# A change to a kernel

A Trainium2 kernel in raw Bass. Each change is traced through the code before it is run; then its result is given, and at the end why.

## The inputs

From the reference program:

~~~python
D_MODEL = 1024
BATCH = 1
SEQ = 256
DEPTH = 2
GRID_W = 64
CTX_LEN = 256
ATTN_HEADS = 4
ATTN_HEAD_DIM = 64
ATTN_V_DIM = 2 * ATTN_HEAD_DIM
ATTN_WIDTH = ATTN_HEADS * ATTN_V_DIM
CONV_WIDTH = D_MODEL // 4
CONV_K = 3
POOL_WIDTH = D_MODEL // 4
POOL_WINDOWS = (2, 4, 8, 16)
POOL_GROUPS = len(POOL_WINDOWS)
POOL_GROUP_DIM = POOL_WIDTH // POOL_GROUPS
MIX_WIDTH = ATTN_WIDTH + CONV_WIDTH + POOL_WIDTH
D_FF = 2816
ROPE_BASE = 10000.0
Q_BLOCK = 128
N_MOD = 9
EPS = 1e-6
COL_SIZES = (ATTN_WIDTH, ATTN_WIDTH, ATTN_WIDTH, CONV_WIDTH, CONV_WIDTH, CONV_WIDTH, POOL_WIDTH)
COL_SPLITS = tuple(int(v) for v in np.cumsum(COL_SIZES)[:-1])
IN_COLS = sum(COL_SIZES)
kernel_name = "hymba_diffattn_conv_pool_macaron_dit"
_drawn_inputs = setup_inputs
def setup_inputs(seed: int = 0) -> dict:
    key = jax.random.key(seed)
    ks = jax.random.split(key, 20)
    def n(k, shape, s):
        return jax.random.normal(k, shape, jnp.float32) * s
    return {
        "x": n(ks[0], (BATCH, SEQ, D_MODEL), 1.0),
        "c": n(ks[1], (BATCH, D_MODEL), 1.0),
        "ctx": n(ks[2], (BATCH, CTX_LEN, D_MODEL), 1.0),
        "c_ctx": n(ks[3], (D_MODEL,), 1.0),
        "norm_w": 1.0 + n(ks[4], (DEPTH, 3, D_MODEL), 0.1),
        "w_mod": n(ks[5], (DEPTH, D_MODEL, N_MOD * D_MODEL), 0.5 * D_MODEL ** -0.5),
        "b_mod": n(ks[6], (DEPTH, N_MOD * D_MODEL), 0.02),
        "ffn1_w_gu": n(ks[7], (DEPTH, D_MODEL, 2 * D_FF), D_MODEL ** -0.5),
        "ffn1_w_down": n(ks[8], (DEPTH, D_FF, D_MODEL), D_FF ** -0.5),
        "ffn2_w_gu": n(ks[9], (DEPTH, D_MODEL, 2 * D_FF), D_MODEL ** -0.5),
        "ffn2_w_down": n(ks[10], (DEPTH, D_FF, D_MODEL), D_FF ** -0.5),
        "w_in": n(ks[11], (DEPTH, D_MODEL, IN_COLS), D_MODEL ** -0.5),
        "w_out": n(ks[12], (DEPTH, MIX_WIDTH, D_MODEL), MIX_WIDTH ** -0.5),
        "q_norm_w": 1.0 + n(ks[13], (DEPTH, ATTN_HEAD_DIM), 0.1),
        "k_norm_w": 1.0 + n(ks[14], (DEPTH, ATTN_HEAD_DIM), 0.1),
        "lambda_qk": n(ks[15], (DEPTH, 4, ATTN_HEAD_DIM), 0.1),
        "subln_w": 1.0 + n(ks[16], (DEPTH, ATTN_V_DIM), 0.1),
        "conv_w": n(ks[17], (DEPTH, CONV_K, CONV_WIDTH), CONV_K ** -0.5),
        "pool_w": n(ks[18], (DEPTH, POOL_GROUPS, POOL_GROUP_DIM, POOL_GROUP_DIM), POOL_GROUP_DIM ** -0.5),
        "pool_scale": 1.0 + n(ks[19], (DEPTH, POOL_WIDTH), 0.1),
    }
def setup_inputs(seed=0):
    import zlib
    import numpy as np
    out = dict(_drawn_inputs(seed))
    spreads = {}
    factors = {'q_norm_w': 5.227, 'k_norm_w': 5.438, 'lambda_qk': 8.0, 'pool_scale': 3.214}
    for name, (base, spread) in spreads.items():
        noise = np.random.default_rng([zlib.crc32(name.encode()), seed]).standard_normal(out[name].shape)
        drawn = base * np.exp(spread * noise) if base else spread * noise
        out[name] = __import__('jax').numpy.asarray(drawn.astype(out[name].dtype))
    for name, factor in factors.items():
        out[name] = (out[name] * factor).astype(out[name].dtype)
    return out
~~~

## The kernel

This version passes the check below. Parts that the changes do not touch are left out, as marked.

~~~python
import math
from contextlib import ExitStack
import numpy as np
import concourse.bass as bass
from concourse import mybir
from concourse.alu_op_type import AluOpType as ALU
F32, F32R = mybir.dt.float32, mybir.dt.float32r
ACT = mybir.ActivationFunctionType
AX = mybir.AxisListType
P = 128
D = 1024
DC = D // P
S = 256
T = 2 * S
DEPTH = 2
F_FF = 2816
FC = F_FF // P
# ... lines 18 to 27 left out
RING = 5
SPL = 4
GU = 2 * FC
DN = FC
# ... lines 32 to 35 left out
OQ = CQ + CB
# ... lines 37 to 42 left out
NB = DEPTH * PER_LAYER
HN = D // 2
PAIRS = DC // 2
KQ = DC // 2
UNITS = DEPTH * N_MOD * 2
UC = HN // P * 2
# ... lines 49 to 51 left out
START_UNITS = 4
X_PARTS = 4
WARM = 9
SPARE_BANK = 2
EARLY_MODS = 2
ROWS_BANKS, TURN_BANKS = (5, 7), (6, 3)
# ... lines 58 to 72 stand in the diff
HALVES_DN = 5
DN_BANKS = ((0, 1, 2, 3), (4, 6, 7, 5))
FIRST = 3
FIRST_BANKS = ((0, 1, 2), (0, 1, 2), (5, 6, 7), (0, 1, 2), (0, 1, 2), (0, 1, 2))
STAT_BANK = (4, 3, 4, 3, 3, 4)
OUT_BANKS = ((4, 5, 6, 7), (0, 1, 2, 3))
# ... lines 79 to 82 left out
for _name, _n in (("c", DC * 2), ("norm_w", DEPTH * 3 * DC * 2), ("b_mod", DEPTH * N_MOD * DC * 2),
                  ("eps", 1), ("sel", 2), ("ones", P),
                  ("qw", DEPTH), ("kw", DEPTH), ("subln", DEPTH), ("conv", DEPTH * 2 * 3),
                  ("pscale", DEPTH * 2),
                  ("cos", S), ("sin", S), ("rcnt", 2 * S), ("halves", P),
                  ("ident", P), ("poolw", DEPTH * 2 * P)):
# ... lines 89 to 92 left out
NLAM = DEPTH * 4 * DH
def program(nc, wstream, wmod, cols, x_t, out):
    with ExitStack() as ctx:
        def sb(name, shape, dt=F32):
            return ctx.enter_context(nc.sbuf_tensor(name, shape, dt))
        def sem(name):
            return ctx.enter_context(nc.semaphore(name))
        cb = sb("cb", [P, 2, D])
        ring = ExitStack()
        raw = ring.enter_context(nc.sbuf_tensor("raw", [P, RING, BLK], F32))
        ring.close()
# ... lines 104 to 119 left out
        qh = heads.enter_context(nc.sbuf_tensor("qh", [P, 3, T], F32R))
        kh = heads.enter_context(nc.sbuf_tensor("kh", [P, 4, T], F32R))
        heads.close()
# ... lines 123 to 126 left out
        shared_b = sb("shared_b", [P, 4 * T])
        sil = shared_b[:, 0:2 * T].rearrange("p (a t) -> p a t", a=2)
        af = shared_b[:, 2 * T:4 * T].rearrange("p (a t) -> p a t", a=2)
        lnv = shared_b[:, 0:T]
        rstd = shared_b[:, T:2 * T]
        xt = shared_b[:, 2 * T:4 * T].rearrange("p (a t) -> p a t", a=4)
        rstd_last = shared_b[:, T + S:2 * T]
        gu_last = af[:, :, S:T]
        hidden = ExitStack()
        al = hidden.enter_context(nc.sbuf_tensor("al", [P, FC * T], F32R))
        ah = hidden.enter_context(nc.sbuf_tensor("ah", [P, FC * T], F32R))
        hidden.close()
        xh_last = al[:, 0:DC * T].rearrange("p (c t) -> p c t", c=DC)
        xl_last = al[:, DC * T:2 * DC * T].rearrange("p (c t) -> p c t", c=DC)
        hidden_last = ah[:, 0:2 * FC * S].rearrange("p (j v t) -> p j v t", j=FC, v=2)
        rounded = ExitStack()
        hid = rounded.enter_context(nc.sbuf_tensor("hid", [P, FC * T], F32))
        tlo = rounded.enter_context(nc.sbuf_tensor("tlo", [P, 4, KQ, 2, P], F32R))
        slo = rounded.enter_context(nc.sbuf_tensor("slo", [P, 3, KQ, P], F32R))
        thi = rounded.enter_context(nc.sbuf_tensor("thi", [P, 4, KQ, 2, P], F32R))
        shi = rounded.enter_context(nc.sbuf_tensor("shi", [P, 3, KQ, P], F32R))
        rounded.close()
        sums = ExitStack()
        sums.enter_context(nc.sbuf_tensor("sums_behind", [P, FC * T], F32))
# ... lines 151 to 160 stand in the diff
        wm0 = wm0_place.enter_context(nc.sbuf_tensor("wm0", [P, DC, 2, 2 * HN], F32))
        wm0_rows = wm0_place.enter_context(nc.sbuf_tensor("wm0_rows", [P, 2, EARLY_MODS * P], F32))
        lamk = wm0_place.enter_context(nc.sbuf_tensor("lamk", [P, NLAM], F32))
        lamt = wm0_place.enter_context(nc.sbuf_tensor("lamt", [P, 2, DH], F32))
        wm0_place.close()
        heads_low = ExitStack()
        kql = heads_low.enter_context(nc.sbuf_tensor("kql", [P, 8, T], F32R))
        heads_low.close()
        kq = sb("kq", [P, 8, T])
        vt = sb("vt", [P, 4, T])
        fifth = ExitStack()
        fifth.enter_context(nc.sbuf_tensor("five", [P, 5, T], F32))
        qh_last = fifth.enter_context(nc.sbuf_tensor("qh_last", [P, T], F32R))
        fifth.close()
        cx = sb("cx", [P, 8, T])
        out_squares = ExitStack()
        osq = out_squares.enter_context(nc.sbuf_tensor("osq", [P, 2, T], F32R))
        out_squares.close()
# ... lines 179 to 183 left out
        squares = ExitStack()
        sqh = squares.enter_context(nc.sbuf_tensor("sqh", [P, 2, T], F32R))
        sql = squares.enter_context(nc.sbuf_tensor("sql", [P, 2, T], F32R))
        squares.close()
# ... lines 188 to 202 left out
        ps = ctx.enter_context(nc.psum_tensor("ps", [P, 8, T], F32))
# ... lines 204 to 212 left out
        block_done = sem("block_done")
# ... lines 214 to 237 left out
        silu_done = sem("silu_done")
        mul_done = sem("mul_done")
# ... lines 240 to 293 left out
        x_sum = sem("x_sum")
        tsum_done = sem("tsum_done")
        thi_done = sem("thi_done")
        tlo_done = sem("tlo_done")
        wsum_done = sem("wsum_done")
# ... lines 299 to 309 stand in the diff
        def kq_high(b):
            return kh[:, b, :] if b < 4 else qh[:, b - 4, :] if b < 7 else qh_last[:, :]
        def width(m):
            return T if m < 5 else S
        def normed(d):
# ... lines 315 to 365 left out
        def idle_bank(p):
            return 6 + (p // 2 + 1) % 2
        def gu_bank(f, b):
            return FIRST_BANKS[3 * (f // 2) + 2 * (f % 2)][b] if b < FIRST else b % 4
        def seven(f, j):
# ... lines 371 to 376 stand in the diff
            return 2 * PAIRS * (u - START_UNITS)
        B_win = [PER_LAYER * l + FFN for l in range(DEPTH)]
        lam_init = [0.8 - 0.6 * math.exp(-0.3 * l) for l in range(DEPTH)]
        block = ctx.enter_context(nc.Block())
        @block.sync
        def _(sp):
# ... lines 383 to 405 left out
            for n in range(RING, NB):
                sp.wait_ge(block_done, n - RING + 1)
# ... lines 408 to 413 left out
        def _(pool):
# ... lines 415 to 433 left out
            def conv_pool_low(l):
                w = ntile(l)
                for k, c in enumerate(TAIL_CHUNKS[:4]):
# ... lines 437 to 439 left out
                    pool.tensor_tensor(xl[:, c, 0:w], cx[:, c, 0:w], xh32[:, c, 0:w], ALU.subtract)\
# ... lines 441 to 449 left out
        def _(act):
            x_sums = [0]
            def split(n):
                act.wait_ge(raw_in[n % RING], 16 * (n // RING + 1))
                if n >= SPL:
                    act.wait_ge(block_done, n - SPL + 1)
                act.activation(whi[:, n % SPL, :, :].rearrange("p a b -> p (a b)"), raw[:, n % RING, :], ACT.Copy)\
# ... lines 457 to 460 left out
            def silu(f, j, n0, w):
                act.wait_ge(block_done, n0 + 2 * j + 2)
                if FC * f + j >= 2:
                    act.wait_ge(mul_done, FC * f + j - 1)
                act.activation(sil[:, j % 2, 0:w], ps[:, gu_bank(f, 2 * j), 0:w], ACT.Silu).then_inc(silu_done, 1)
# ... lines 466 to 472 stand in the diff
            def x_sums_high():
                for k in range(4):
                    act.wait_ge(tsum_done, 4 * x_sums[0] + k + 1)
                    act.activation(thi[:, k, :, :, :], t32[:, k, :, :, :], ACT.Copy).then_inc(thi_done, 1)
                x_sums[0] += 1
            def weight_sums_high(f, j, n):
                k = seventh(f, j)
                split(n)
# ... lines 481 to 499 stand in the diff
                m = 3 * l + st
# ... lines 501 to 506 stand in the diff
                        act.wait_ge(cb_in, 16)
                        act.activation(cb[:, :, :], cb[:, :, :], ACT.Silu).then_inc(cb_done, 1)
                        act.wait_ge(cols2_in, 16)
                        act.activation(halves_r[:, :], col("halves", 0, P), ACT.Copy).then_inc(halves_in, 1)
                        act.activation(ones_r[:, :], col("ones", 0, P), ACT.Copy).then_inc(ones_in, 1)
                    if seven(f, j + 1):
                        weight_sums_high(f, j + 1, n + 2)
                    if j == 3:
                        x_sums_high()
                    for c in HALVES_AT[f].get(j, ()):
                        hidden_high(f, c)
                    if seven(f, j):
# ... lines 519 to 525 stand in the diff
                for b in range(HALF):
                    split_next(n0 + GU + b)
                    for c in range(HALVES_DN + 2 * b, min(HALVES_DN + 2 * b + 2, FC)):
                        hidden_high(f, c)
                for d in range(JOINT):
                    square(m + 1, d)
# ... lines 532 to 542 left out
            def ffn_last():
                f, w = 3, S
                F0 = FC * f
                n0 = PER_LAYER + FFN + MIX
                for j in range(FC):
# ... lines 548 to 555 left out
                    act.wait_ge(block_done, n0 + 2 * j + 2)
                    if j >= 2:
                        act.wait_ge(mul_done, F0 + j - 1)
# ... lines 559 to 561 left out
                    else:
                        act.activation(low_products(j), ps[:, b:b + 2, S:T], ACT.Copy).then_inc(srow_done, 1)
                    split_next(n0 + 2 * j + 1)
                    act.wait_ge(gu_scaled, j + 1)
                    act.wait_ge(mul_done, F0 + j - 1)
                    if 2 * j < WIDE_FROM:
                        act.wait_ge(srow_done, j + 1)
                        act.activation(sil[:, j % 2, 0:w], gu_last[:, 0, :], ACT.Silu, bias=srow[:, j % 2, 0, 0:1])\
                            .then_inc(silu_done, 1)
                    else:
                        act.activation(sil[:, j % 2, 0:w], gu_last[:, 0, :], ACT.Silu).then_inc(silu_done, 1)
# ... lines 573 to 619 left out
            def mixer(l):
# ... lines 621 to 635 left out
                def head_high(b):
                    act.wait_ge(qk_ready, 8 * l + b + 1)
                    act.activation(kq_high(b)[:, 0:wid(b)], kq[:, b, 0:wid(b)], ACT.Copy).then_inc(kq_hi, 1)
                for b in range(QKB):
                    split_next(n0 + b)
                    act.wait_ge(block_done, n0 + b + 1)
                    act.activation(kq[:, b, 0:wid(b)], ps[:, b % 4, 0:wid(b)], ACT.Copy).then_inc(evac, 1)
# ... lines 643 to 674 left out
                def conv_out(j):
                    act.wait_ge(block_done, n0 + CQ + j + 1)
                    act.activation(cx[:, C_SLOTS[j], 0:w], ps[:, 6 + j % 2, 0:w], ACT.Copy).then_inc(evac, 1)
# ... lines 678 to 706 left out
                def chunk_high(k):
                    c = TAIL_CHUNKS[k]
                    act.wait_ge(y_done, 4 * l + k + 1)
                    act.activation(xh[:, c, 0:w], cx[:, c, 0:w], ACT.Copy).then_inc(ch_done, 1)
                def tile_high(t):
                    act.wait_ge(os_done, TB[l] + t + 1)
                    act.activation(xh[:, 0:H, t * P:(t + 1) * P], of[:, t, :, :], ACT.Copy).then_inc(yh_done, 1)
# ... lines 714 to 723 left out
                act.wait_ge(block_done, n0 + CQ)
                for t in sorted(range(4), key=value_copied):
                    act.activation(vt[:, t, :], ps[:, 4 + t, :], ACT.Copy).then_inc(evac, 1)
# ... lines 727 to 765 left out
                else:
                    act.wait_ge(mod_col, UNITS)
                    act.activation(xh_last[:, :, S:XW], modc[:, N_MOD + 6, :, :], ACT.Copy).then_inc(shift_hi, 1)
# ... lines 769 to 778 left out
            act.activation(cs[:, :], col("c", 0, DC * 2), ACT.Silu).then_inc(cs_done, 1)
# ... lines 780 to 821 left out
        def _(dve):
# ... lines 823 to 836 left out
            def mod_pair(u, p, junk=products):
# ... lines 838 to 842 left out
                for v in range(2 if u < X_ONLY else 1):
                    at = u * UC + 2 * p + v
# ... lines 845 to 850 left out
            def mod_columns(u0, n):
                flat = modc[:, :, :, :].rearrange("p a b c -> p (a b c)")[:, u0 * UC:(u0 + n) * UC]
                dve.tensor_tensor(flat, flat, col("b_mod", u0 * UC, n * UC), ALU.add).then_inc(mod_col, n)
            def hidden(f, j, w):
                dve.wait_ge(silu_done, FC * f + j + 1)
                dve.tensor_tensor(hid[:, j * T:j * T + w], sil[:, j % 2, 0:w], ps[:, gu_bank(f, 2 * j + 1), 0:w],
                                  ALU.mult).then_inc(mul_done, 1)
            def hidden_low(f, j):
                dve.wait_ge(ah_done, FC * f + j + 1)
                if f < 3:
                    dst = slice(j * T, (j + 1) * T)
                    dve.tensor_tensor(al[:, dst], hid[:, dst], ah[:, dst].bitcast(F32), ALU.subtract).then_inc(al_done, 1)
                    return
                dve.tensor_tensor(hidden_last[:, j, 1, :], af[:, j % 2, 0:S], hidden_last[:, j, 0, :].bitcast(F32),
                                  ALU.subtract).then_inc(al_done, 1)
            def x_whole():
                for c in range(0, DC, 2):
                    dve.tensor_tensor(x32[:, c:c + 2, :, :, :].rearrange("p c s h t -> p (c s h t)"),
                                      xh32[:, c:c + 2, :].rearrange("p c t -> p (c t)"),
                                      xl[:, c:c + 2, :].bitcast(F32).rearrange("p c t -> p (c t)"), ALU.add)\
                        .then_inc(x_sum, 1)
            def x_sums(g):
                def quarter(c, h):
                    return x32[:, c:c + KQ, :, h, :].rearrange("p c s t -> p (c s) t")
                def token_sum(i):
                    return t32[:, i, :, :, :].rearrange("p c s t -> p (c s) t")
                b11, b12, b21, b22 = quarter(0, 0), quarter(0, 1), quarter(KQ, 0), quarter(KQ, 1)
                dve.wait_ge(x_sum, 4 * g + 4)
                dve.tensor_tensor(token_sum(0), b11, b12, ALU.subtract).then_inc(tsum_done, 1)
                dve.tensor_tensor(token_sum(1), b22, b12, ALU.subtract).then_inc(tsum_done, 1)
                dve.wait_ge(tsum_done, 4 * g + 1)
                dve.scalar_tensor_tensor(token_sum(2), token_sum(0), -1.0, b22, ALU.mult, ALU.subtract)\
                    .then_inc(tsum_done, 1)
                dve.wait_ge(tsum_done, 4 * g + 3)
                dve.scalar_tensor_tensor(token_sum(3), token_sum(2), -1.0, b21, ALU.mult, ALU.subtract)\
                    .then_inc(tsum_done, 1)
            def x_sums_low(g):
                for k in range(4):
                    dve.wait_ge(thi_done, 4 * g + k + 1)
                    dve.tensor_tensor(tlo[:, k, :, :, :], t32[:, k, :, :, :], thi[:, k, :, :, :].bitcast(F32),
                                      ALU.subtract).then_inc(tlo_done, 1)
            def weight_sums(f, j, n):
                k = seventh(f, j)
# ... lines 894 to 902 stand in the diff
                dve.tensor_tensor(s32[:, 1, :], s32[:, 0, :], gate[:, 0:h], ALU.add).then_inc(wsum_done, 1)
                dve.wait_ge(wsum_done, 4 * k + 3)
# ... lines 905 to 913 stand in the diff
                return a.rearrange("p (o t) -> p o t", o=1).broadcast_to([P, 2, S])
            def pair_of(a):
# ... lines 916 to 935 stand in the diff
            def seven_mul(f, j):
                k = seventh(f, j)
                dve.wait_ge(ups_done, k + 1)
                dve.wait_ge(silu_done, FC * f + j + 1)
                dve.scalar_tensor_tensor(hid[:, j * T:(j + 1) * T], ups, -1.0, sil[:, j % 2, :], ALU.mult, ALU.mult)                    .then_inc(mul_done, 1)
# ... lines 941 to 945 left out
            def update(m, d, bank, s=None):
                for v in range(streams(m + 1)) if s is None else (s,):
                    ins = dve.scalar_tensor_tensor(h[:, d, v * S:(v + 1) * S], ps[:, bank, v * S:(v + 1) * S],
                                                   gcol[:, m, d, v:v + 1], h[:, d, v * S:(v + 1) * S],
                                                   ALU.mult, ALU.add)
                ins.then_inc(h_done, 1)
            def update_wide(m, d, bank):
                own(dve.scalar_tensor_tensor(h[:, d, 0:S], ps[:, bank, S:2 * S], gcol[:, m, d, 0:1], h[:, d, 0:S],
                                             ALU.mult, ALU.add))
                dve.scalar_tensor_tensor(h[:, d, 0:S], ps[:, bank, 0:S], gcol[:, m, d, 0:1], h[:, d, 0:S],
                                         ALU.mult, ALU.add).then_inc(h_done, 1)
            def add_square(m, d, s=None):
# ... lines 958 to 964 left out
                else:
                    dve.wait_ge(ssq_done, add_count(m, d, q) - 1)
                    dve.tensor_tensor(ssq[:, a:b], ssq[:, a:b], sq[:, d % 2, a:b], ALU.add).then_inc(ssq_done, 1)
# ... lines 968 to 998 left out
            def part(m, d, s, n):
# ... lines 1000 to 1004 left out
                elif m == 1:
                    dve.wait_ge(block_done, n - TAIL + k + 1)
                else:
                    dve.wait_ge(block_done, n)
# ... lines 1009 to 1034 left out
            def ffn(l, st):
# ... lines 1036 to 1045 left out
                for j in range(FC):
                    n = n0 + 2 * j
                    if not seven(f, j + 2) and not seven(f, j + 1):
                        split_next(n)
                    if seven(f, j + 1):
                        if not seven(f, j - 1):
                            weight_sums(f, j + 1, n + 2)
                        dve.wait_ge(wsum_done, 4 * seventh(f, j + 1) + 4)
# ... lines 1054 to 1064 left out
                    mods(MODS_GU[f].get(j, 0))
                    if f == 0 and j == 1:
                        dve.wait_ge(lam_in, 16)
                        lambda_sums()
                    if seven(f, j):
                        seven_begin(f, j)
                        seven_end(f, j)
                        if seven(f, j + 2):
                            weight_sums(f, j + 2, n + 4)
# ... lines 1074 to 1080 stand in the diff
                nd = n0 + GU
                for b in range(HALF):
                    if b < HALF - 1:
                        split_next(nd + b)
                    for c in range(HALVES_DN + 2 * b, min(HALVES_DN + 2 * b + 2, FC)):
                        hidden_low(f, c)
                    mods(MODS_DN[f].get(b, 0), shared_b[:, 2 * T:4 * T])
# ... lines 1088 to 1092 left out
                dve.wait_ge(block_done, nd + HALF)
# ... lines 1094 to 1099 left out
                for b in range(HALF - TAIL):
                    split_next(nd + b)
                    mods(MODS_DN[f].get(HALF + b, 0), shared_b[:, 2 * T:4 * T])
# ... lines 1103 to 1108 left out
                dve.wait_ge(block_done, nd + HALF - TAIL)
# ... lines 1110 to 1112 left out
            def low_last(d):
                dve.wait_ge(ha_hi, d + 1)
                dve.scalar_tensor_tensor(xl_last[:, d, 0:S], h[:, d, 0:S], acol[:, 5, d, 0:1],
                                         xh_last[:, d, 0:S].bitcast(F32), ALU.mult, ALU.subtract).then_inc(ha_lo, 1)
            def ffn_last():
# ... lines 1118 to 1122 left out
                for j in range(FC):
# ... lines 1124 to 1135 left out
                    else:
                        dve.tensor_tensor(gu_last, ps[:, b:b + 2, 0:S], low_products(j), ALU.add).then_inc(gu_scaled, 1)
                    split_next(n0 + 2 * j + 1)
                    for d in normed_at(j):
                        dve.wait_ge(xn_hi, d + 1)
                        dve.scalar_tensor_tensor(xh[:, d, S:T], normed(d), modc[:, N_MOD + 6, d, 0:1],
                                                 xh[:, d, 0:S].bitcast(F32), ALU.add, ALU.subtract).then_inc(xn_lo, 1)
                    dve.wait_ge(gu_scaled, j + 1)
                    dve.wait_ge(silu_done, F0 + j + 1)
                    if 2 * j < WIDE_FROM:
                        dve.scalar_tensor_tensor(af[:, j % 2, 0:w], gu_last[:, 1, :], srow[:, j % 2, 1, 0:1],
                                                 sil[:, j % 2, 0:w], ALU.add, ALU.mult).then_inc(mul_done, 1)
                    else:
                        dve.tensor_tensor(af[:, j % 2, 0:w], gu_last[:, 1, :], sil[:, j % 2, 0:w], ALU.mult)\
                            .then_inc(mul_done, 1)
# ... lines 1151 to 1154 left out
                dve.wait_ge(block_done, nd + HALF)
# ... lines 1156 to 1160 left out
                for d in range(JOINT, DC):
                    if d < DC - 1:
                        dve.wait_ge(part_done, PART0[m] + d - JOINT + 1)
                    else:
                        dve.wait_ge(block_done, nd + HALF)
# ... lines 1166 to 1202 left out
            def pool_end(l, c):
                ns = ntile(l) // S
                u = cx[:, 6 + c, 0:ns * S].rearrange("p (s t) -> p s t", t=S)
                dve.tensor_tensor(u, cy[:, 0:ns, :], u, ALU.subtract).then_inc(pooled_done, 1)
# ... lines 1207 to 1214 left out
            def rope(l, b):
# ... lines 1216 to 1224 left out
                dve.tensor_tensor(kq[:, b, 0:S], kq[:, b, 0:S], rot[:, :], ALU.add).then_inc(qk_ready, 1)
            def head_low(l, b):
                wb = T if b < 4 else ntile(l)
                dve.wait_ge(kq_hi, 8 * l + b + 1)
                dve.tensor_tensor(kql[:, b, 0:wb], kq[:, b, 0:wb], kq_high(b)[:, 0:wb].bitcast(F32),
                                  ALU.subtract).then_inc(kq_lo, 1)
# ... lines 1231 to 1248 left out
            def mixer(l):
# ... lines 1250 to 1321 left out
                for p in range(1, STEPS):
# ... lines 1323 to 1340 left out
                    if l == 1 and p == 14:
                        dve.wait_ge(ch_done, 4 * l + 1)
                        dve.tensor_tensor(xl[:, TAIL_CHUNKS[0], 0:w], cx[:, TAIL_CHUNKS[0], 0:w],
                                          xh32[:, TAIL_CHUNKS[0], 0:w], ALU.subtract).then_inc(cl_first, 1)
# ... lines 1345 to 1376 left out
                if l == 0:
                    for d in range(JOINT):
                        split_next(n0 + OQ + d)
                        dve.wait_ge(block_done, n0 + OQ + d + 1)
# ... lines 1381 to 1387 left out
                dve.tensor_tensor(xl_last[:, :, S:XW], modc[:, N_MOD + 6, :, :], xh_last[:, :, S:XW].bitcast(F32),
                                  ALU.subtract).then_inc(shift_lo, 1)
                for d in range(DC):
                    dve.wait_ge(block_done, n0 + OQ + d + 1)
# ... lines 1392 to 1438 left out
        def _(pe):
# ... lines 1440 to 1443 left out
            def column_block(n, bank, a, b, last=True, middle=(DC, None, None)):
# ... lines 1445 to 1450 left out
                if last:
                    ins.then_inc(block_done, 1)
                return ins
            def first_blocks(m, n):
                for s in range(streams(m)):
                    a, b = s * S, (s + 1) * S
                    last = s == streams(m) - 1
                    for c in range(DC):
                        pe.wait_ge(xl_done, xstep(m, c, s))
                        for q in range(2):
# ... lines 1461 to 1465 left out
                            if last and c == DC - 1:
                                ins.then_inc(block_done, 1)
# ... lines 1468 to 1475 left out
            def ffn_last():
# ... lines 1477 to 1479 left out
                def first_part(q, chunks):
# ... lines 1481 to 1486 left out
                    if chunks[-1] == DC - 1:
                        ins.then_inc(block_done, 1)
# ... lines 1489 to 1495 left out
                for b in range(FIRST, GU):
# ... lines 1497 to 1503 left out
                    ins.then_inc(block_done, 1)
                def down(hf, b, order, parts=0):
                    n = n0 + GU + HALF * hf + b
                    banks = DN_BANKS[1 - hf]
# ... lines 1508 to 1520 left out
                    ins.then_inc(block_done, 1)
# ... lines 1522 to 1524 left out
                for b in range(HALF):
                    pe.wait_ge(al_done, FC * f + 2 * b + 2)
                    down(0, b, by_row)
                pe.wait_ge(gu_scaled, FC)
# ... lines 1529 to 1550 left out
            def start_chunk(q, d):
# ... lines 1552 to 1557 left out
                if d == DC - 1:
                    ins.then_inc(block_done, 1)
# ... lines 1560 to 1604 left out
            def seven_products(f, j, n):
                k = seventh(f, j)
                gate, up = (n % SPL, n % RING), ((n + 1) % SPL, (n + 1) % RING)
                def product(bank, at, weight, moving):
                    out = ps[:, bank, at:at + S].rearrange("p (s t) -> p s t", s=2)
                    for q in range(KQ):
                        hi_w, lo_w = weight(q)
                        hi_x, lo_x = moving(q)
                        ins = three(out, hi_w, lo_w, hi_x, lo_x, q == 0, q == KQ - 1)
                    return ins
# ... lines 1615 to 1636 stand in the diff
                pe.wait_ge(ssq_done, add_count(m, DC - 1, q))
                pe.matmul(ps[:, STAT_BANK[m], a:b], col("ones", 0, P), ssq[:, a:b], start=True, stop=True)\
                    .then_inc(stat_done, 1)
            def ffn(l, st):
                f = 2 * l + (st == 2)
                m = 3 * l + st
                n0 = PER_LAYER * l + (0 if st == 0 else FFN + MIX)
                w = width(m)
                F0 = FC * f
# ... lines 1646 to 1650 left out
                for j in range(2, FC):
                    pe.wait_ge(mul_done, F0 + j - 1)
                    if seven(f, j):
# ... lines 1654 to 1657 left out
                def down(hf, b, order, banks, a=0, z=w, first=0, final=HALF - 1, parts=0):
                    n = n0 + GU + HALF * hf + b
                    pe.wait_ge(lo_done, n + 1)
                    for r, d in order:
                        if hf == 0 and b == 0 and r == 0:
                            pe.wait_ge(mul_done, F0 + FC - (d < 2))
                        src = (2 * b + r) * T
                        ins = three(ps[:, banks[d], a:z], whi[:, n % SPL, 4 * r + d, :],
# ... lines 1666 to 1673 left out
                for b in range(HALF):
                    pe.wait_ge(al_done, F0 + 2 * b + 2)
                    down(0, b, pairs if b == 0 else by_row, DN_BANKS[0]).then_inc(block_done, 1)
                main = HALF - TAIL
                for b in range(main):
                    down(1, b, by_row, DN_BANKS[1], final=main - 1).then_inc(block_done, 1)
# ... lines 1680 to 1684 left out
                for b in range(main, HALF - 1):
                    down(1, b, by_row, DN_BANKS[1], S, T, first=main).then_inc(block_done, 1)
                    if b == main:
                        norm_stat(m + 1, 0)
                down(1, HALF - 1, by_bank, DN_BANKS[1], S, T, first=main, parts=3).then_inc(block_done, 1)
            def mixer(l):
# ... lines 1691 to 1719 left out
                def value_block(b):
# ... lines 1721 to 1729 left out
                    ins.then_inc(block_done, 1)
# ... lines 1731 to 1802 left out
                def half_block(p):
                    j, half = divmod(p, 2)
# ... lines 1805 to 1817 left out
                    if half == 1:
                        ins.then_inc(block_done, 1)
                    elif j == CB - 1:
                        ins.then_inc(x_free, 1)
                def out_part(d, chunks, a, b, start=False, stop=False, last=False):
# ... lines 1823 to 1827 left out
                    if last:
                        ins.then_inc(block_done, 1)
# ... lines 1830 to 1878 left out
                for s in range(2):
                    for d in range(JOINT, OB):
                        if s == 1:
                            pe.wait_ge(h_done, h_count(m, d - 4, 0))
                        half = column_block(n0 + OQ + d, OUT_BANKS[s][d % 4], s * S, (s + 1) * S, last=False)
                        half.then_inc(block_done if s else part_done, 1)
# ... lines 1885 to 1898 left out
def kernel(x, c, ctx, c_ctx, norm_w, w_mod, b_mod, ffn1_w_gu, ffn1_w_down, ffn2_w_gu, ffn2_w_down,
# ... lines 1900 to 1925 left out
    def two(a):
# ... lines 1927 to 1972 left out
~~~

## The check

Each version is built for the chip and then run in the instruction-level simulator with its race detector on. The run must end, and the outputs must be finite and agree with the reference within bounds. A version can fail by a data race, a semaphore race, a deadlock, NaN or inf, wrong values, a read of memory that it has not written, or a refusal by the build. The simulator fills memory that was never written with NaN and refuses most reads of bytes that still belong to an earlier tile.

## Change 1, to the kernel above

~~~diff
--- before.py
+++ after.py
@@ -58,15 +58,16 @@
 UNIT_AT = {0: (4, 12), 1: (16, 9), 2: (25, 11)}
 LATE_UNIT = 15
 X_ONLY = 28
-SEVENS = ((7, 11, 15, 19),
-          (4, 6, 8, 10, 12, 14, 16, 18, 20),
-          (4, 6, 8, 10, 12, 14, 16, 18, 20))
-MODS_GU = ({2: 1, 3: 1, 4: 2, 5: 2, 7: 2, 8: 2, 9: 2, 11: 2, 12: 2, 13: 2, 15: 2, 16: 2, 17: 2, 19: 2, 20: 2, 21: 1},
-           {1: 1, 5: 1, 7: 2, 9: 2, 10: 1, 11: 1, 12: 1, 13: 1, 14: 1, 15: 2, 17: 2, 19: 2, 20: 1},
-           {1: 1, 5: 1, 6: 1, 7: 2, 9: 2, 11: 2, 12: 1, 13: 2, 14: 2, 15: 2, 16: 2, 17: 2, 18: 2, 19: 2, 20: 2})
+SEVENS = ((7, 9, 11, 14, 17, 19),
+          (4, 5, 7, 8, 10, 11, 13, 14, 16, 18, 20),
+          (4, 5, 7, 8, 10, 11, 13, 14, 16, 18, 20))
+MODS_GU = ({2: 1, 3: 1, 4: 2, 5: 2, 6: 2, 8: 2, 9: 1, 10: 2, 11: 1, 12: 2, 13: 2, 14: 1, 15: 2, 16: 2, 18: 2, 19: 2, 20: 2},
+           {1: 1, 2: 1, 6: 2, 9: 2, 12: 2, 14: 1, 15: 2, 16: 1, 17: 2, 19: 2, 20: 2},
+           {1: 1, 2: 1, 6: 2, 9: 2, 11: 2, 12: 2, 13: 2, 14: 2, 15: 2, 16: 2, 17: 2, 18: 2, 19: 2, 20: 2})
 MODS_DN = ({0: 1, 1: 1, 2: 1, 3: 1, 4: 1, 5: 1, 6: 1, 7: 1, 8: 1, 9: 1, 10: 1, 11: 1, 12: 2, 13: 1, 14: 1, 15: 1, 16: 1, 17: 1},
            {0: 1, 1: 1, 2: 1, 3: 1, 4: 1, 5: 1, 6: 1, 7: 1, 8: 1, 9: 1, 10: 1, 11: 1, 12: 1, 13: 1, 14: 1, 15: 1, 16: 1, 17: 1},
            {0: 1, 1: 1, 2: 1, 3: 1, 4: 1, 5: 1, 6: 1, 7: 1, 8: 1, 9: 1, 10: 1, 11: 1, 12: 1, 13: 1, 14: 1, 15: 1, 16: 1, 17: 1})
+SECOND = ((), (5, 8, 11, 14), (5, 8, 11, 14))
 HALVES_AT = ({20: (0, 1), 21: (2, 3, 4)},
              {21: (0, 1, 2, 3, 4)},
              {21: (0, 1, 2, 3, 4)})
@@ -151,10 +152,20 @@
         t32 = sums.enter_context(nc.sbuf_tensor("t32", [P, 4, KQ, 2, P], F32))
         s32 = sums.enter_context(nc.sbuf_tensor("s32", [P, 3, KQ * P], F32))
         sums.close()
+        more = ExitStack()
+        more.enter_context(nc.sbuf_tensor("more_behind", [P, 16 * T], F32))
+        s32_more = more.enter_context(nc.sbuf_tensor("s32_more", [P, 3, KQ * P], F32))
+        shi_more = more.enter_context(nc.sbuf_tensor("shi_more", [P, 3, KQ, P], F32R))
+        more.close()
+        more_low = ExitStack()
+        more_low.enter_context(nc.sbuf_tensor("more_low_behind", [P, 16 * T], F32))
+        slo_more = more_low.enter_context(nc.sbuf_tensor("slo_more", [P, 3, KQ, P], F32R))
+        more_low.close()
+        s32s, shis, slos = (s32, s32_more), (shi, shi_more), (slo, slo_more)
         x32 = hid[:, 11 * T:19 * T].rearrange("p (c s h t) -> p c s h t", c=DC, s=2, h=2)
         xh_half = xh[:, :, :].rearrange("p c (s h t) -> p c s h t", s=2, h=2)
         xl_half = xl[:, :, :].rearrange("p c (s h t) -> p c s h t", s=2, h=2)
-        first_up = shared_b[:, 2 * T:3 * T]
+        firsts = shared_b[:, 2 * T:3 * T].rearrange("p (a t) -> p a t", a=2)
         two_ups = shared_b[:, 3 * T:4 * T]
         ups = ssq
         wm0_place = ExitStack()
@@ -299,11 +310,12 @@
         shi_done = sem("shi_done")
         slo_done = sem("slo_done")
         product1 = sem("product1")
-        products26 = sem("products26")
-        products75 = sem("products75")
-        products43 = sem("products43")
+        product6 = sem("product6")
+        product5 = sem("product5")
+        product3 = sem("product3")
         s1_done = sem("s1_done")
         gate_a = sem("gate_a")
+        silu_a = sem("silu_a")
         two_done = sem("two_done")
         ups_done = sem("ups_done")
         gate_b = sem("gate_b")
@@ -371,6 +383,14 @@
             return f < 3 and j in SEVENS[f]
         def seventh(f, j):
             return sum(len(SEVENS[i]) for i in range(f)) + SEVENS[f].index(j)
+        def sums_at(f, j):
+            return int(j in SECOND[f])
+        def seven_banks(f, j):
+            return (7, 2 * j % 4, 2 * j % 4 + 1) if sums_at(f, j) else (4, 5, 6)
+        def sums_used(f, j):
+            same = [seventh(g, i) for g in range(DEPTH + 1) for i in SEVENS[g]
+                    if (g, i) < (f, j) and sums_at(g, i) == sums_at(f, j)]
+            return max(same) + 1 if same else 0
         def sevens_until(f):
             return sum(len(SEVENS[i]) for i in range(f + 1))
         def unit_steps(u):
@@ -466,7 +486,7 @@
             def hidden_high(f, j):
                 act.wait_ge(mul_done, FC * f + j + 1)
                 if f < 3:
-                    act.wait_ge(products43, sevens_until(f))
+                    act.wait_ge(product3, sevens_until(f))
                     act.activation(ah[:, j * T:(j + 1) * T], hid[:, j * T:(j + 1) * T], ACT.Copy).then_inc(ah_done, 1)
                     return
                 act.activation(hidden_last[:, j, 0, :], af[:, j % 2, 0:S], ACT.Copy).then_inc(ah_done, 1)
@@ -481,19 +501,25 @@
                 act.wait_ge(wsum_done, 4 * k + 2)
                 split(n + 1)
                 act.wait_ge(wsum_done, 4 * k + 4)
-                act.activation(shi[:, :, :, :].rearrange("p k c n -> p (k c n)"),
-                               s32[:, :, :].rearrange("p k n -> p (k n)"), ACT.Copy).then_inc(shi_done, 1)
+                a = sums_at(f, j)
+                act.activation(shis[a][:, :, :, :].rearrange("p k c n -> p (k c n)"),
+                               s32s[a][:, :, :].rearrange("p k n -> p (k n)"), ACT.Copy).then_inc(shi_done, 1)
+            def first_copy(f, j):
+                k = seventh(f, j)
+                if k >= 2:
+                    act.wait_ge(two_done, k - 1)
+                act.wait_ge(product1, k + 1)
+                act.activation(firsts[:, k % 2, :], ps[:, seven_banks(f, j)[2], S:T], ACT.Copy).then_inc(s1_done, 1)
             def silu_seven(f, j):
                 k = seventh(f, j)
-                act.wait_ge(product1, k + 1)
                 act.wait_ge(mul_done, FC * f + j - 1)
-                act.activation(ups[:, 0:S], ps[:, 7, 0:S], ACT.Copy).then_inc(s1_done, 1)
                 halves = sil[:, j % 2, :].rearrange("p (s h t) -> p s h t", s=2, h=2)
-                gates = first_up.rearrange("p (h s t) -> p h s t", h=2, s=2)
                 act.wait_ge(gate_a, k + 1)
-                act.activation(halves[:, :, 0, :], gates[:, 0, :, :], ACT.Silu)
+                act.activation(halves[:, :, 0, :], ups[:, 0:S].rearrange("p (s t) -> p s t", s=2), ACT.Silu)\
+                    .then_inc(silu_a, 1)
                 act.wait_ge(gate_b, k + 1)
-                act.activation(halves[:, :, 1, :], gates[:, 1, :, :], ACT.Silu).then_inc(silu_done, 1)
+                act.activation(halves[:, :, 1, :], two_ups[:, S:T].rearrange("p (s t) -> p s t", s=2), ACT.Silu)\
+                    .then_inc(silu_done, 1)
             def ffn(l, st):
                 f = 2 * l + (st == 2)
                 n0 = PER_LAYER * l + (0 if st == 0 else FFN + MIX)
@@ -501,6 +527,8 @@
                 w = width(m)
                 for j in range(FC):
                     n = n0 + 2 * j
+                    if seven(f, j):
+                        first_copy(f, j)
                     if not seven(f, j + 2) and not seven(f, j + 1):
                         split_next(n)
                     if f == 0 and j == 1:
@@ -519,7 +547,7 @@
                         silu_seven(f, j)
                     else:
                         silu(f, j, n0, w)
-                    if seven(f, j + 1):
+                    if seven(f, j + 1) and not seven(f, j + 2):
                         split_next(n)
                     if not seven(f, j + 2):
                         split_next(n + 1)
@@ -894,9 +922,9 @@
                 gate, up = raw[:, n % RING, :], raw[:, (n + 1) % RING, :]
                 dve.wait_ge(raw_in[n % RING], 16 * (n // RING + 1))
                 dve.wait_ge(raw_in[(n + 1) % RING], 16 * ((n + 1) // RING + 1))
-                if k:
-                    dve.wait_ge(products43, k)
-                h = KQ * P
+                if sums_used(f, j):
+                    dve.wait_ge(product3, sums_used(f, j))
+                h, s32 = KQ * P, s32s[sums_at(f, j)]
                 dve.tensor_tensor(s32[:, 0, :], up[:, 0:h], up[:, h:2 * h], ALU.add).then_inc(wsum_done, 1)
                 dve.tensor_tensor(up[:, 0:h], up[:, 0:h], gate[:, 0:h], ALU.add).then_inc(wsum_done, 1)
                 dve.wait_ge(wsum_done, 4 * k + 1)
@@ -905,9 +933,10 @@
                 dve.tensor_tensor(s32[:, 2, :], s32[:, 1, :], gate[:, h:2 * h], ALU.add).then_inc(wsum_done, 1)
             def weight_sums_low(f, j):
                 dve.wait_ge(shi_done, seventh(f, j) + 1)
-                dve.tensor_tensor(slo[:, :, :, :].rearrange("p k c n -> p (k c n)"),
-                                  s32[:, :, :].rearrange("p k n -> p (k n)"),
-                                  shi[:, :, :, :].rearrange("p k c n -> p (k c n)").bitcast(F32), ALU.subtract)\
+                a = sums_at(f, j)
+                dve.tensor_tensor(slos[a][:, :, :, :].rearrange("p k c n -> p (k c n)"),
+                                  s32s[a][:, :, :].rearrange("p k n -> p (k n)"),
+                                  shis[a][:, :, :, :].rearrange("p k c n -> p (k c n)").bitcast(F32), ALU.subtract)\
                     .then_inc(slo_done, 1)
             banks = ps[:, :, :].rearrange("p b t -> p (b t)")
             def twice(a):
@@ -916,20 +945,24 @@
                 return a.rearrange("p (o t) -> p o t", o=2)
             def seven_begin(f, j):
                 k = seventh(f, j)
+                first, _, two = seven_banks(f, j)
                 dve.wait_ge(s1_done, k + 1)
-                dve.wait_ge(products26, k + 1)
-                dve.tensor_tensor(pair_of(first_up), twice(ups[:, 0:S]), pair_of(ps[:, 4, :]), ALU.add)\
+                dve.wait_ge(product6, k + 1)
+                dve.wait_ge(mul_done, FC * f + j)
+                dve.tensor_tensor(pair_of(ups), twice(firsts[:, k % 2, :]), pair_of(ps[:, first, :]), ALU.add)\
                     .then_inc(gate_a, 1)
                 dve.wait_ge(gate_a, k + 1)
-                dve.wait_ge(products75, k + 1)
-                dve.tensor_tensor(pair_of(two_ups), twice(first_up[:, S:T]), pair_of(ps[:, 6, :]), ALU.add)\
+                dve.wait_ge(product5, k + 1)
+                dve.tensor_tensor(pair_of(two_ups), twice(ups[:, S:T]), pair_of(ps[:, two, :]), ALU.add)\
                     .then_inc(two_done, 1)
             def seven_end(f, j):
                 k = seventh(f, j)
+                at = seven_banks(f, j)[1]
                 dve.wait_ge(two_done, k + 1)
-                dve.wait_ge(products43, k + 1)
-                last = banks[:, 5 * T:8 * T].rearrange("p (a t) -> p a t", a=2)[:, :, 0:S]
-                dve.tensor_tensor(first_up[:, S:T], two_ups[:, S:T], ps[:, 5, S:T], ALU.add).then_inc(gate_b, 1)
+                dve.wait_ge(product3, k + 1)
+                last = banks[:, at * T:(at + 3) * T].rearrange("p (a t) -> p a t", a=2)[:, :, 0:S]
+                dve.tensor_tensor(two_ups[:, S:T], two_ups[:, S:T], ps[:, at, S:T], ALU.add).then_inc(gate_b, 1)
+                dve.wait_ge(silu_a, k + 1)
                 dve.tensor_tensor(ups.rearrange("p (s h t) -> p h s t", s=2, h=2),
                                   twice(two_ups[:, 0:S]).rearrange("p h (s t) -> p h s t", s=2),
                                   last.rearrange("p h (s t) -> p h s t", s=2), ALU.add).then_inc(ups_done, 1)
@@ -1074,7 +1107,7 @@
                         seven_mul(f, j)
                     else:
                         hidden(f, j, w)
-                    if seven(f, j + 1):
+                    if seven(f, j + 1) and not seven(f, j + 2):
                         split_next(n)
                     if not seven(f, j + 2):
                         split_next(n + 1)
@@ -1615,22 +1648,25 @@
                 def in_block(slots, c):
                     return lambda q: (whi[:, slots[0], c + q, :], wlo[:, slots[1], c + q, :])
                 def of_sums(i):
-                    return lambda q: (shi[:, i, q, :], slo[:, i, q, :])
+                    return lambda q: (shis[a][:, i, q, :], slos[a][:, i, q, :])
                 def half(c, h):
                     return lambda q: (xh_half[:, c + q, :, h, :], xl_half[:, c + q, :, h, :])
                 def of_x(i):
                     return lambda q: (thi[:, i, q, :, :], tlo[:, i, q, :, :])
+                a = sums_at(f, j)
+                one, four, two = seven_banks(f, j)
                 pe.wait_ge(lo_done, n + 1)
-                product(7, 0, in_block(gate, 0), half(0, 0)).then_inc(product1, 1)
-                product(4, 0, in_block(gate, KQ), half(KQ, 0)).then_inc(block_done, 1)
+                product(two, S, in_block(gate, 0), half(0, 0)).then_inc(product1, 1)
+                product(one, 0, in_block(gate, KQ), half(KQ, 0)).then_inc(block_done, 1)
                 pe.wait_ge(lo_done, n + 2)
                 pe.wait_ge(tlo_done, 4 * f + 4)
-                product(5, 0, in_block(up, KQ), of_x(3))
-                product(6, 0, in_block(up, 0), of_x(1)).then_inc(block_done, 1)
+                product(four, 0, in_block(up, KQ), of_x(3))
+                pe.wait_ge(s1_done, k + 1)
+                product(two, 0, in_block(up, 0), of_x(1)).then_inc(block_done, 1)
                 pe.wait_ge(slo_done, k + 1)
-                product(4, S, of_sums(1), of_x(2)).then_inc(products26, 1)
-                product(6, S, of_sums(0), of_x(0)).then_inc(products75, 1)
-                product(5, S, of_sums(2), half(KQ, 1)).then_inc(products43, 1)
+                product(one, S, of_sums(1), of_x(2)).then_inc(product6, 1)
+                product(two, S, of_sums(0), of_x(0)).then_inc(product5, 1)
+                product(four, S, of_sums(2), half(KQ, 1)).then_inc(product3, 1)
             def norm_stat(m, s=None):
                 a, b = (0, width(m)) if s is None else (s * S, s * S + S)
                 q = s or 0
~~~

### Trace

1. The diff, in order.
- Tables: `SEVENS` gains neighbouring entries (4,5), (7,8), (10,11), (13,14); `MODS_GU` is re-spread; `SECOND` is new.
- SBUF: `s32_more`, `shi_more`, `slo_more` are laid behind 16*T; `firsts` replaces `first_up`.
- Semaphores: three are renamed (`product6`, `product5`, `product3`) and `silu_a` is added.
- Helpers: `sums_at`, `seven_banks`, `sums_used`.
- ACT: `hidden_high` waits on `product3`; sums use a selected buffer; `first_copy` is new; `silu_seven` reads `ups` and `two_ups`; `split_next` gets a guard.
- DVE: sums use a selected buffer; `seven_begin` and `seven_end` use new banks; the same guard.
- PE: product 1 moves from bank 7 to `two` at S, with a wait on `s1_done`.

2. Tables. Old f=0 pairs: 1+1+13*2+1 = 29; new: 1+1+12*2+3 = 29. f=1: 18 and 18. f=2: 26 and 26. The totals at phase end agree. Loads of the mod weights and any mid-phase deadline are in left-out lines.

3. New SBUF places. With `T` = `KQ*P` = 512, `s32_more` and `slo_more` are both units 16T to 19T from the base of `al`/`hid`; `shi_more` is 19T to 22T. Nothing grows past FC*T. Does sharing `s32_more` with `slo_more` corrupt? The subtraction writes each element over its own source, after ACT has read `s32` (`shi_done`), as `slo` already lies on `s32` at 30T.

4. Does 16T to 19T collide with `x32` (11T to 19T of `hid`)? First second-set use is j=5, whose `weight_sums` runs on DVE at j=4. `x_sums_high` on ACT at j=3 waits for all four `tsum_done`, ahead of ACT's SiLU for j=3, which DVE's mul 3 needs. So DVE's `x_sums` reads are issued and complete before j=4. Upper end: `hid` slots 16 and on are written from j=16; the last second-set use is j=14, and DVE's `seven_end(14)` waits `product3` before that. Slots 11 to 15 do not overlap. Previous `al` readers are PE down products that precede this FFN's normalised input. The region is free in time.

5. Sum scheduling on DVE, f=1. j=3: `weight_sums(4)`. j=4: `seven(5)` and not `seven(3)`, so `weight_sums(5)`. j=5: after its end, `seven(7)`, so sums for 7. j=6: skipped, since `seven(5)`. j=7: sums for 8. j=8: sums for 10. j=10: 11. j=11: 13. j=13: 14. j=14: 16. j=16: 18. j=18: 20. Each appears once and in k order, so the `4 * k` counts on `wsum_done` hold. f=0: 7 at j=6, 9 at 7, 11 at 9, 14 at 13, 17 at 16, 19 at 17.

6. Reuse of sum buffers. `sums_used(1,7)` finds 4 and waits its `product3`; `sums_used(1,8)` finds 5; `sums_used(1,5)` is 0, with no earlier user under that name; `sums_used(2,5)` finds f=1 j=14. `shi` is overwritten only after `wsum_done` 4k+4, which follows that wait.

7. Block splitting. The skip rules imply `split_next(n)` handles block n+4. At j=3 (4 and 5 seven) nothing is split for 5; old code would call `split_next(n)` under `seven(j+1)`, and the new guard stops that double split. At j=4 (5 seven, 6 not) both blocks of 6 are split. At j=5 (7 seven) none. At j=6 (7, 8) none. Every block is split once, in order. The lines producing the low halves are left out.

8. PSUM banks. j=5: (7,2,3); j=8: (7,0,1); j=11: (7,2,3); j=14: (7,0,1). PE waits `mul_done` F0+j-1, so j-2 is finished. At j=5 banks 2, 3 last held j=3: done. At j=8 banks 0, 1 last held j=6: done. At j=11 banks 2, 3 held j=9, bank 7 held j=8: done. At j=7 banks 4 to 6 held j=4. Neighbours 4 and 5 are disjoint, as are 7 and 8. f=1's first blocks use 5, 6, 7 for j=0 and 1, finished by j=4. f=0's 7 and 9 share 4 to 6, and PE at 9 waits for mul 7.

9. Collisions inside one seven. The Trainium skill's PSUM page says two engines on one bank and quadrant at once raise an error, even in different columns. ACT reads `two` at S:T after `product1`; PE meanwhile writes `one` and `four`, then `pe.wait_ge(s1_done, k + 1)` precedes the write at `two` 0. DVE reads `one` after `product6`, PE's last write there. DVE reads `two` after `product5`; PE is on `four`. `seven_end` reads `four` and `two` after `product3`. No overlap.

10. Accumulation. Product 1's columns are overwritten by product 5 after the copy. Each group closes before the next in its bank starts, so the clearing of written bits named by the PSUM page harms no open sum.

11. Arithmetic. `ups` = [P1+P2, P1+P6]; `two_ups` = ups[S:T] + [`two` low, `two` high]; `two_ups[S:T]` += `four` high gives the second gate; `ups` becomes two_ups[0:S] + (`four` low, `two` high). `last` strides 1.5T from `at`: bank `at` low half, then bank `at+1` high half, and `two` = `at+1` in all three layouts (5/6, 2/3, 0/1). This equals the old sums. One PSUM tensor input per VectorE add.

12. Buffer lifetimes. `firsts[k % 2]` is rewritten after `two_done` k-1, so seven k-2 has read it. `ups` is rewritten after `silu_a`; at the next begin, `mul_done` FC*f+j covers `seven_mul`'s read. `two_ups` read by ACT is done before `seven_mul` by `silu_done`. Does ACT's write of `firsts` race DVE's mod junk in `shared_b[2T:4T]`? The printed down-phase junk precedes DVE work that `product1` depends on. The default `products` buffer's place is left out.

13. Cycles. `first_copy(5)` needs PE at 5, which needs mul 3, low blocks produced at DVE j=4 and PE's products for 4; those need `s1_done` for 4, already made at the start of ACT's j=4. At j=4 DVE waits for ACT's sums for 5, issued after `first_copy(4)`, which needs only mul 2 and low blocks from j=3. DVE's `silu_a` wait needs ACT's `silu_seven`, which needs `gate_a`, issued earlier. No cycle closes.

14. Weighing. No printed fault remains. The riskiest new access is PE's write of bank `two` beside ACT's read of product 1, closed by `pe.wait_ge(s1_done, k + 1)`; next is the reuse of `hid` from 16T, closed by `product3` in `seven_end(14)`. What stays open lies in left-out lines: mod pacing and `products`. The forecast is a pass.

Verdict before the run: it passes the check (chance of passing: 80 in 100).

### Result

The version passed the check. It also gave the right result on a Trainium2 chip.

## Why change 1 passed

A near version failed with a data race:

~~~text
PsumBankConflict: PSUM bank conflict (core 0): Activation READ(ps) and the earlier PE WRITE(ps) both use PSUM bank 5, partitions 0-31, and nothing orders them: the earlier instruction is PE instruction #462 and engine Activation is only synchronized with PE instructions through #443.
Prior Instruction I-7927 :  PE Matmult out=[dt.float32@ps_set+2560:[[4096, 128], [1, 256]]] in=[dt.float32r@thi_set+3584:[[4096, 128], [1, 256]], dt.float32r@whi_set+3840:[[4096, 128], [1, 128]]] start_tensor_calc=False stop_tensor_calc=False tile_size=(128, 128) tile_position=(0, 0) 
[cut]
~~~

From that version to this one:

~~~diff
--- before.py
+++ after.py
@@ -510,5 +510,5 @@
                     act.wait_ge(two_done, k - 1)
                 act.wait_ge(product1, k + 1)
-                act.activation(firsts[:, k % 2, :], ps[:, seven_banks(f, j)[1], S:T], ACT.Copy).then_inc(s1_done, 1)
+                act.activation(firsts[:, k % 2, :], ps[:, seven_banks(f, j)[2], S:T], ACT.Copy).then_inc(s1_done, 1)
             def silu_seven(f, j):
                 k = seventh(f, j)
@@ -1657,14 +1657,14 @@
                 one, four, two = seven_banks(f, j)
                 pe.wait_ge(lo_done, n + 1)
-                product(four, S, in_block(gate, 0), half(0, 0)).then_inc(product1, 1)
+                product(two, S, in_block(gate, 0), half(0, 0)).then_inc(product1, 1)
                 product(one, 0, in_block(gate, KQ), half(KQ, 0)).then_inc(block_done, 1)
                 pe.wait_ge(lo_done, n + 2)
                 pe.wait_ge(tlo_done, 4 * f + 4)
                 product(four, 0, in_block(up, KQ), of_x(3))
+                pe.wait_ge(s1_done, k + 1)
                 product(two, 0, in_block(up, 0), of_x(1)).then_inc(block_done, 1)
                 pe.wait_ge(slo_done, k + 1)
                 product(one, S, of_sums(1), of_x(2)).then_inc(product6, 1)
                 product(two, S, of_sums(0), of_x(0)).then_inc(product5, 1)
-                pe.wait_ge(s1_done, k + 1)
                 product(four, S, of_sums(2), half(KQ, 1)).then_inc(product3, 1)
             def norm_stat(m, s=None):
~~~

The place most easily broken is the ACT copy of product 1. The previous kernel gave that product bank 7, which nothing else in the block wrote. Now it shares a bank with later products, so PE could write the bank while ACT reads it.

The code puts it in the high half of bank `two`. PE next fills `one` and `four`, and reaches `two` again only after `pe.wait_ge(s1_done, k + 1)`, which the copy in `first_copy` raises when it completes.

The near version put product 1 in `four` and read it there. Its next write to that bank, `product(four, 0, in_block(up, KQ), of_x(3))`, came before any `s1_done` wait; the wait stood only before the last product. The message fits: out `ps_set+2560` is 5*512, the low half of bank 5, and `thi_set+3584` is 3*1024+512, so `of_x(3)` at q=2. The message does not print the Activation READ. In the passing version `product(four, 0, in_block(up, KQ), of_x(3))` still writes bank 5 with no new wait before it, and only product 1 and its copy have left that bank, so the reader was the copy.

The deciding rule is the skill's PSUM page, and the message agrees: two engines may not touch one bank and quadrant together, even at different columns. The other PSUM reads are held by `product6`, `product5` and `product3`, each on the last PE write into the bank or banks read.

The trace in hindsight. The forecast was right. Step 9 decided it: ACT reads the high half of `two` while PE fills `one` and `four`, and the `s1_done` wait stands before the write to `two` at 0. The near version's message shows what happens when no wait on the copy stands before the first later write to the bank being copied.

The counts hold on recounting: 29, 18 and 26 mods; s32_more at 16T to 19T, banks 2, 3 for j=5 and 0, 1 for j=8.

Steps 2, 7 and 12 rest partly on left-out lines: mod deadlines, the body of `split_next` and the place of `products`. The pass settles those for the simulator, and the chip run gave the right result.

To carry over. When a product moves into a PSUM bank that later products also write, and its reader waits for that product alone and not for the last PE write into the bank, find the first later PE write to that bank in any columns, and check that a wait on the reader's completion stands before it.
